# A change to a kernel

A Trainium2 kernel in raw Bass. Each change is traced through the code before it is run; then its result is given, and at the end why.

## The inputs

From the reference program:

~~~python
D_MODEL = 1024
BATCH = 1
SEQ = 256
DEPTH = 2
CTX_LEN = 256
GRID_W = 64
N_MIXERS = 4
Q_BLOCK = 128
ROPE_THETA = 10000.0
NORM_EPS = 1e-6
N_MOD = 9
D_FF = 2816
NEG_INF = -1e30
DA_QK_DIM = 64
DA_HEADS = D_MODEL // (2 * DA_QK_DIM)
DA_V_DIM = 2 * DA_QK_DIM
DA_QKV = 2 * DA_HEADS * 2 * DA_QK_DIM + DA_HEADS * DA_V_DIM
GA_HEAD_DIM = 128
GA_HEADS = D_MODEL // GA_HEAD_DIM
GA_KV_HEADS = 2
MLA_HEADS = 16
MLA_Q_RANK = 256
MLA_KV_RANK = 128
MLA_NOPE_DIM = 64
MLA_ROPE_DIM = 32
MLA_V_DIM = 64
SWA_HEAD_DIM = 64
SWA_HEADS = D_MODEL // SWA_HEAD_DIM
SWA_KV_HEADS = 2
WINDOW = 128
BAND = Q_BLOCK + 2 * WINDOW
DEPTH_2 = 1
HEAD_DIM = 64
DSA_GROUPS = ((128, 1), (512, 4), (2048, 16))
DSA_HEADS_PER_GROUP = 4
DSA_HEADS = DSA_HEADS_PER_GROUP * len(DSA_GROUPS)
MOBA_HEADS = 8
MOBA_BLOCK = 256
MOBA_TOPK = 3
MOBA_Q_CHUNK = 64
D_FF_2 = ((8 * D_MODEL // 3 + 127) // 128) * 128
DSA_WIDTH = DSA_HEADS * HEAD_DIM
MOBA_WIDTH = MOBA_HEADS * HEAD_DIM
EPS = 1e-6
NEG = -1e30
def setup_inputs(seed=0):
    out = dict(first_inputs(seed))
    for name, value in second_inputs(seed + 1).items():
        if name != "x":
            out[name + "_2"] = value
    return out
def setup_inputs(seed=0):
    import zlib
    import numpy as np
    out = dict(_drawn_inputs(seed))
    spreads = {}
    factors = {'da_subln': 4.321,
     'ga_q_norm': 8.0,
     'ga_k_norm': 8.0,
     'norm_ffn1_2': 8.0,
     'norm_mix_2': 8.0,
     'norm_ffn2_2': 23.447,
     'norm_final_2': 8.123}
    for name, (base, spread) in spreads.items():
        noise = np.random.default_rng([zlib.crc32(name.encode()), seed]).standard_normal(out[name].shape)
        drawn = base * np.exp(spread * noise) if base else spread * noise
        out[name] = __import__('jax').numpy.asarray(drawn.astype(out[name].dtype))
    for name, factor in factors.items():
        out[name] = (out[name] * factor).astype(out[name].dtype)
    return out
~~~

## The kernel

This version passes the check below. Parts that the changes do not touch are left out, as marked.

~~~python
import numpy as np
import concourse.bass as bass
import concourse.mybir as mybir
D = 1024
CH = D // 128
CTX, SEQ = 256, 256
TOK = CTX + SEQ
FULL, LAT = slice(0, TOK), slice(CTX, TOK)
DFF = 2816
FCH = DFF // 128
EPS = 1e-6
MASKED = -1e30
GRID_W = 64
# ... lines 14 to 19 stand in the diff
DSA_GROUPS = ((128, 1), (512, 4), (2048, 16))
DSA_HPG = 4
MOBA_HEADS, HEAD64 = 8, 64
LAMBDA_INIT = 0.2
MODS = 9 * CH
# ... lines 25 to 28 left out
COL = {}
# ... lines 30 to 32 left out
    COL[_name] = _at
    _at += _n
NCOL = _at
# ... lines 36 to 41 left out
def sub_blocks():
    spec = [("ffn", FULL, FULL, 0, 0), ("da", FULL, FULL, 0, 1), ("ffn", FULL, FULL, 0, 2),
            ("ffn", FULL, FULL, 1, 0), ("ga", FULL, LAT, 1, 1), ("ffn", LAT, LAT, 1, 2),
            ("ffn", LAT, LAT, None, 0), ("b2", LAT, LAT, None, 1), ("ffn", LAT, LAT, None, 2)]
    ada, at = {}, ADA_FIRST
    for n, body in ((0, (FCH - ADA_FREE) // 2), (2, (FCH - ADA_FREE) // 2), (3, None)):
        out_tiles = sum(ADA_OUT) if body is not None else 0
        body = body if body is not None else (2 * MODS - at) // 4
        ada[n] = (at, body, out_tiles)
# ... lines 51 to 62 stand in the diff
        sums += len(halves(tok_out))
# ... lines 64 to 69 stand in the diff
        out.append(b)
    cols = [TW] * t
    for b in out:
        if b["kind"] == "ffn":
            cols[b["t_out"]:b["t_out"] + 3 * CH] = [128 * (k1 - k0) for k0, k1 in out_parts("ffn")] * CH
# ... lines 75 to 91 left out
def mixer_plan(kind, t0):
# ... lines 93 to 138 left out
    order, turns, ropes, norms, clock, pending = [], 0, 0, 0, 0, []
    heads = done = 0
    def add(op, x):
# ... lines 142 to 158 left out
        u["blocks"] = [(g, kt) for g in range(len(u["set"]["v"])) for kt in range(u["tiles"])]
# ... lines 160 to 168 left out
        it, _, k1 = part
# ... lines 170 to 173 left out
        op, it, _ = pending.pop(n)
# ... lines 175 to 178 left out
        for n, (_, _, due) in enumerate(pending):
# ... lines 180 to 188 left out
    def parts(s):
# ... lines 190 to 203 left out
    for part in lead:
# ... lines 205 to 211 left out
        last = sets[-1]["s"]
# ... lines 213 to 239 left out
        for part in mine[:third]:
# ... lines 241 to 247 left out
        for part in mine[third:2 * third]:
# ... lines 249 to 265 left out
        for part in mine[2 * third:]:
# ... lines 267 to 274 left out
def build(nc, A):
    F32, F32R = mybir.dt.float32, mybir.dt.float32r
    ACT, ALU, AX = mybir.ActivationFunctionType, mybir.AluOpType, mybir.AxisListType
    BLOCKS, COLS = sub_blocks()
# ... lines 279 to 294 left out
    take, _ = region(H0)
    h = take("h", [CH, TOK])
    take, _ = region(U0)
    u_hi, u_lo = take("u_hi", [CH, TOK], F32R), take("u_lo", [CH, TOK], F32R)
    take, _ = region(U0)
    y = take("y", [CH, TOK])
    take, _ = region(U0)
    final = take("final", [CH, SEQ])
    take, _ = region(GU0)
    gu_hi, gu_lo = take("gu_hi", [FCH, TOK], F32R), take("gu_lo", [FCH, TOK], F32R)
    take, _ = region(GU0 + 4 * TOK * 4)
    first_a = take("first_a", [7, D])
    take, _ = region(GU0 + FCH * TOK * 4)
    first_b = take("first_b", [9, D])
    take, _ = region(U0)
    sq_first = take("sq_first", [CH, TOK])
    take, _ = region(U0 + CH * TOK * 4)
    lam_t = take("lam_t", [2, DA_QK])
    take, _ = region(GU0 + (FCH - ADA_FREE) * TOK * 4)
    ada_hi = take("ada_hi", [2, D])
    take, _ = region(GU0 + (2 * FCH - ADA_FREE) * TOK * 4)
    ada_lo = take("ada_lo", [2, D])
    take, _ = region(U0 + CH * TOK * 4)
    ada_out = take("ada_out", [ADA_SLOTS, D])
    take, _ = region(GU0)
# ... lines 320 to 339 left out
    take, _ = region(MIX0 - (2 * SEQ + 2 * 768 + 2 * 768 + 2048) * 4)
    sig_a, sig_b, mg = take("sig_a", [2, SEQ]), take("sig_b", [2, SEQ]), take("mg", [2, SEQ])
    take, _ = region(RING0)
    w_raw, w_hi = take("w_raw", [RING, TW]), take("w_hi", [RING, TW], F32R)
    take, _ = region(RING0)
# ... lines 345 to 347 left out
    col = take("col", [NCOL])
    mcol = take("mcol", [2, 2 * MODS])
    a_col, g_col = take("a_col", [12, CH]), take("g_col", [12, CH])
    ones = take("ones", [128])
    rstd = take("rstd", [TOK])
    sqsum = rstd
    sq = take("sq", [2, TOK])
    s_up = sq
    ada_sum = take("ada_sum", [2, 2])
    silu_c, silu_t = take("silu_c", [2, D]), take("silu_t", [CH, 2])
    stat = take("stat", [4, 8])
    small = take("small", [16])
    assert at[0] <= nc.sbuf_usable_end, at[0] - nc.sbuf_usable_end
    psum = nc.alloc_psum_tensor("psum", [128, 8, 512], F32)
    PVB, SUMS, RSTD = 2, 6, 7
# ... lines 363 to 368 left out
    sem = nc.alloc_semaphore
    raw_landed = [sem(f"raw_landed{i}") for i in range(RING)]
    ada_landed = [sem(f"ada_landed{i}") for i in range(ADA_SLOTS)]
    hi_ready, lo_ready, tile_used = sem("hi_ready"), sem("lo_ready"), sem("tile_used")
    cond_in, tables_in, consts_in, dist_in = sem("cond_in"), sem("tables_in"), sem("consts_in"), sem("dist_in")
    h_in = [sem("h_low_in"), sem("h_high_in")]
    set_up = sem("set_up")
    silu_c_ready, ada_dot, m_done, coefs = sem("silu_c_ready"), sem("ada_dot"), sem("m_done"), sem("coefs")
    silu_t_ready, scale_step = sem("silu_t_ready"), sem("scale_step")
    scale_in, shift_in = [sem(f"scale_in{c}") for c in range(CH)], [sem(f"shift_in{c}") for c in range(CH)]
    first_sq, first_sum, first_rstd = sem("first_sq"), sem("first_sum"), sem("first_rstd")
    shift_sum, shift_ready = sem("shift_sum"), sem("shift_ready")
    lam_sum, lam_exp, lam_ready, lam_step = sem("lam_sum"), sem("lam_exp"), sem("lam_ready"), sem("lam_step")
# ... lines 382 to 387 stand in the diff
    y_evac, ysq_ready, yacc_ready, yss_ready = sem("y_evac"), sem("ysq_ready"), sem("yacc_ready"), sem("yss_ready")
    sqsum_zero, ymul_ready = sem("sqsum_zero"), sem("ymul_ready")
    out_ready, out_done = sem("out_ready"), sem("out_done")
    MS = {}
    for kind in ("da", "ga", "b2"):
        MS[kind] = {name: sem(f"{kind}_{name}") for name in (
# ... lines 394 to 396 left out
    sig_ready, gate_part, gate_sum, mhi_ready, merged_ready = (sem("sig_ready"), sem("gate_part"), sem("gate_sum"),
                                                               sem("mhi_ready"), sem("merged_ready"))
    PAIR0, ADA0 = 2, 2
    def conds(b):
        if b["layer"] is None:
            return [(b["tok"], None)]
        both = [(slice(0, CTX), 2 * b["layer"] + 1), (LAT, 2 * b["layer"])]
        return [x for x in both if b["tok"] in (FULL, x[0])]
# ... lines 405 to 410 left out
    def first_tile(n):
        return first_a[:, n, :] if n < 7 else first_b[:, n - 7, :]
    def u_count(b, p, c):
        return 2 * c + p + 1 if b["n"] == 0 else CH * (b["up"] + p) + c + 1
    def other(tok):
# ... lines 416 to 424 stand in the diff
    def sq_of(c, tok):
# ... lines 426 to 431 stand in the diff
        j, tok, _ = b["pieces"][i]
        if b["split"] and tok == LAT:
            splits = [x for x in BLOCKS if x["split"] and x["n"] < b["n"]]
            return lat_done, sum(len(tail_of(x, LAT)) for x in splits) + tail_of(b, LAT).index(i) + 1
        parts = len(out_parts(b["kind"]))
# ... lines 437 to 442 left out
    def pair_bank(m):
        return PAIR_BANKS[m % 3]
# ... lines 445 to 469 left out
    def pv_bank(kind, s, tok=LAT):
# ... lines 471 to 487 left out
    def _(sp):
# ... lines 489 to 496 left out
        def load(src, t):
            if t >= RING:
                sp.wait_ge(tile_used, t - RING + 1)
            sp.dma_start(w_raw[:, t % RING, 0:COLS[t]], src).then_inc(raw_landed[t % RING], 16)
# ... lines 501 to 505 left out
        sp.dma_start(col[:, :], A["columns"]).then_inc(consts_in, 16)
# ... lines 507 to 512 left out
        for b in BLOCKS:
            t0 = b["t_body"]
            if b["kind"] == "ffn":
# ... lines 516 to 519 left out
                if body_steps and t0:
                    sp.wait_ge(tile_used, t0)
# ... lines 522 to 527 left out
                for j in range(CH):
# ... lines 529 to 531 left out
                    if out_tiles and j < len(ADA_OUT):
                        sp.wait_ge(tile_used, b["t_out"])
                        sp.wait_ge(m_done, first)
                        for x in range(sum(ADA_OUT[:j]), sum(ADA_OUT[:j + 1])):
                            load_ada("output", first + x, x % ADA_SLOTS)
            elif b["kind"] == "b2":
                load_whole(A["b2_qkv"], t0, 0, RING)
                sp.wait_ge(tile_used, t0)
# ... lines 540 to 549 left out
        for half in range(2):
            sp.wait_ge(out_ready, 4 * half + 4)
            c = slice(4 * half, 4 * half + 4)
            sp.dma_start(A["out"][:, c, :], final[:, c, :]).then_inc(out_done, 16)
        sp.wait_ge(out_done, 32)
    @block.gpsimd
    def _(pool):
# ... lines 557 to 563 stand in the diff
            last.then_inc(lo_ready, 1)
        def rests(t, end):
            for n in range(t, end):
                rest(n)
        rests(0, N_TILES)
    @block.scalar
    def _(act):
        logs = [0]
        scalar = nc.scalar
        def head(t):
            slot, cols = t % RING, COLS[t]
            act.wait_ge(raw_landed[slot], 16 * (t // RING + 1))
            scalar.activation(w_hi[:, slot, 0:cols], w_raw[:, slot, 0:cols], ACT.Copy).then_inc(hi_ready, 1)
        def tile_done(t):
            act.wait_ge(tile_used, t + 1)
        made = [0]
        def heads_to(t):
            while made[0] <= min(t, N_TILES - 1):
                head(made[0])
                made[0] += 1
        def refill(t):
            heads_to(t + AHEAD)
        def rstd_of(out, ss, scale, ready, freed=None, log=None):
# ... lines 587 to 595 left out
            scalar.activation(out, log, ACT.Exp, scale=-0.5).then_inc(ready, 1)
        act.wait_ge(cond_in, 16)
        scalar.preload_act_table_set(SILU_SET)
        scalar.activation(silu_t[:, :, :], silu_t[:, :, :], ACT.Silu).then_inc(silu_t_ready, 1)
# ... lines 600 to 608 left out
        def rstd_h(nb, p, tok):
            act.wait_ge(hss_ready, nb["np"] + p + 1)
            total, kept = psum[:, RSTD, tok], rstd[:, tok]
            out, log = (kept, total) if nb.get("raw") else (total, kept)
            rstd_of(out, psum[:, SUMS, tok], 1.0 / D, rstd_h_ready, log=log)
        def rstd_y(b, p, tok):
            act.wait_ge(yss_ready, b["gp"] + p + 1)
            rstd_of(psum[:, SUMS, tok], psum[:, SUMS, tok], 1.0 / D, rstd_y_ready, log=rstd[:, tok])
# ... lines 617 to 623 stand in the diff
                scalar.activation(u_hi[:, c, tok], v1[:, c % 4, tok], ACT.Copy).then_inc(uhi_ready, 1)
            else:
                (_, m), = conds({**nb, "tok": tok})
                scalar.activation(u_hi[:, c, tok], v1[:, c % 4, tok], ACT.Identity, bias=shift_of(nb, m, c))\
                      .then_inc(uhi_ready, 1)
        def first_norm(b):
            heads_to(0)
            act.wait_ge(consts_in, 32)
            scalar.activation(silu_c[:, :, :], silu_c[:, :, :], ACT.Silu).then_inc(silu_c_ready, 1)
# ... lines 633 to 639 left out
            for c in range(CH):
                act.wait_ge(shift_sum, c + 1)
                bias = COL["ada_b"] + c
                scalar.activation(mcol[:, :, c:c + 1], psum[:, SUMS + c % 2, 0:2].rearrange("p (c o) -> p c o", o=1),
                                  ACT.Identity, bias=col[:, bias:bias + 1]).then_inc(shift_ready, 1)
                act.wait_ge(shift_ready, c + 1)
                for p, tok in enumerate(halves(FULL)):
                    u_high(b, p, tok, c)
                heads_to(min(c + 2, 5))
# ... lines 649 to 656 stand in the diff
            def at(point):
                i = late_piece(b, point)
                if i is not None:
                    piece_square(b, i)
                if b["split"] and point in HEADS_AT:
# ... lines 662 to 682 left out
        def ffn_body(b):
            tok, f, t0 = b["tok"], b["f"], b["t_body"]
            scalar.preload_act_table_set(SILU_SET)
            for m in range(FCH):
                gate, up, j = t0 + 2 * m, t0 + 2 * m + 1, m % 2
# ... lines 688 to 700 stand in the diff
            t_end = b["t_out"] + b["out_tiles"]
            if b["split"]:
                mine = [i for i in range(len(pieces)) if i not in tail_of(b, halves(FULL)[1])]
                for i in mine:
                    j, tok, _ = pieces[i]
# ... lines 706 to 710 left out
                    for p in range(len(parts)):
                        t = b["t_out"] + len(parts) * j + p
                        tile_done(t)
                        if p == len(parts) - 1:
                            piece_square(b, i)
# ... lines 716 to 721 stand in the diff
                    tile_done(t)
                    if b["layer"] is not None and p == len(parts) - 1:
                        piece_square(b, i)
                    refill(t)
                if b["layer"] is None:
# ... lines 727 to 729 left out
        def mixer(b):
# ... lines 731 to 733 left out
            scale = {"da": DA_QK ** -0.5, "ga": GA_DIM ** -0.5, "b2": 1.0}[kind]
            normed, last_oss = 0, None
            ss_turn = {}
            def evacuate(x):
# ... lines 738 to 740 left out
                if x["norm"]:
                    if x["sq"] >= 2:
                        act.wait_ge(S["turn_ready"], ss_turn[x["sq"] - 2] + 1)
                    ss_turn[x["sq"]] = x["turn"]
                    scalar.activation(dst, src, ACT.Copy)
                    scalar.activation(n_sq[:, x["sq"] % 2, x["tok"]], src, ACT.Square).then_inc(S["proj_evac"], 1)
                else:
                    s = HEAD64 ** -0.5 if kind == "b2" and x["what"] == "q" else 1.0
                    scalar.activation(dst, src, ACT.Copy, scale=s).then_inc(S["proj_evac"], 1)
                refill(x["t"])
            for op, x, turn in order:
# ... lines 752 to 757 left out
                elif op == "ss":
                    act.wait_ge(S["turn_ready"], turn + 1)
                    if normed:
                        act.wait_ge(S["normed"], normed)
                    normed += 1
                    rstd_of(rs[:, x["tok"]], psum[:, TURN[turn % 2], x["tok"]], 1.0 / GA_DIM, S["rs_ready"], turn_freed(S, turn))
                elif op == "S":
# ... lines 765 to 769 left out
                    for m in range(2 if kind == "da" else 1):
# ... lines 771 to 774 left out
                        scalar.activation(prob[:, U % 2, m * 512:m * 512 + n], src, ACT.Exp,
                                          bias=stat[:, U % 4, 2 + m:3 + m], scale=scale,
                                          accum_out=stat[:, U % 4, 4 + m:5 + m]).then_inc(S["exp_done"], 1)
                elif op == "T":
                    u, a, e = x
                    act.wait_ge(S["turn_ready"], turn + 1)
                    scalar.activation(probT[:, u["U"] % 2, a * 128:e * 128], psum[:, TURN[turn % 2], 0:(e - a) * 128],
                                      ACT.Copy).then_inc(turn_freed(S, turn)[0], 1)
# ... lines 783 to 806 left out
        def gates(b):
            scalar.preload_act_table_set(SIG_SET)
            t0 = b["t_body"] + 30
# ... lines 810 to 828 left out
    def _(dve):
        vec = nc.vector
# ... lines 831 to 833 left out
        vec.memset(ones[:, :], 1.0).then_inc(set_up, 1)
        vec.memset(eps, EPS).then_inc(set_up, 1)
        for c in range(1, CH):
# ... lines 837 to 840 left out
            vec.tensor_tensor(sq_first[:, c, :] if c == CH - 1 else total, sq_first[:, 0, :] if c == 1 else total,
                              sq_first[:, c, :], ALU.add).then_inc(first_sum, 1)
        dve.wait_ge(consts_in, 32)
        for m in range(2):
            l0 = COL["lambda"] + 2 * m * DA_QK
            vec.tensor_tensor_reduce(out=lam_t[:, m, :], in0=col[:, l0:l0 + DA_QK], in1=col[:, l0 + DA_QK:l0 + 2 * DA_QK],
                                     scale=1.0, scalar=0.0, op0=ALU.mult, op1=ALU.add,
# ... lines 848 to 856 left out
        def ada(tile, n, junk):
            dve.wait_ge(m_done, n - 1)
# ... lines 859 to 864 left out
            bias = COL["ada_b"] + n
            vec.tensor_scalar(mcol[:, :, n:n + 1], ada_sum[:, n % 2, :].rearrange("p (c o) -> p c o", o=1),
                              col[:, bias:bias + 1], None, ALU.add).then_inc(m_done, 1)
# ... lines 868 to 870 left out
        def ada_finish(n0, n1):
            dve.wait_ge(m_done, n1)
            for layer in range(2):
                for part in range(3):
                    scale, gate = (MODS * layer + (3 * part + w) * CH for w in (1, 2))
                    pre = COL["norm_g"] + (6 * layer + 2 * part) * CH
                    post = pre + CH
                    for c in range(2):
                        n = 3 * (2 * layer + c) + part
                        if n0 < scale + CH <= n1:
                            vec.scalar_tensor_tensor(out=a_col[:, n, :], in0=mcol[:, c, scale:scale + CH], scalar=1.0,
                                                     in1=col[:, pre:pre + CH], op0=ALU.add, op1=ALU.mult).then_inc(coefs, 1)
                            n_coefs[0] += 1
                        if n0 < gate + CH <= n1:
                            vec.scalar_tensor_tensor(out=g_col[:, n, :], in0=mcol[:, c, gate:gate + CH],
                                                     scalar=1.0 if part == 1 else 0.5, in1=col[:, post:post + CH],
                                                     op0=ALU.mult, op1=ALU.mult).then_inc(coefs, 1)
# ... lines 888 to 897 stand in the diff
            done = (CH - 1) * (nb["np"] + p) + c - 1
            dve.wait_ge(hsq_ready, CH * (nb["np"] + p) + c + 1)
            if c > 1:
                dve.wait_ge(hacc_ready, done)
            total = psum[:, RSTD, tok]
            out = sq_of(c, tok) if c == CH - 1 else total
            vec.tensor_tensor(out, sq_of(0, tok) if c == 1 else total, sq_of(c, tok), ALU.add).then_inc(hacc_ready, 1)
        def v_part(nb, p, tok, c, r=None):
            (_, m), = conds({**nb, "tok": tok})
            vec.scalar_tensor_tensor(out=v1[:, c % 4, tok], in0=h[:, c, tok], scalar=norm_gain(nb, m, c),
                                     in1=psum[:, RSTD, tok] if r is None else r[:, tok],
                                     op0=ALU.mult, op1=ALU.mult).then_inc(v1_ready, 1)
        def u_low(nb, p, tok, c):
# ... lines 911 to 917 stand in the diff
            else:
                last = vec.scalar_tensor_tensor(out=u_lo[:, c, tok], in0=v1[:, c % 4, tok], scalar=shift_of(nb, m, c),
                                                in1=u_hi[:, c, tok].bitcast(F32), op0=ALU.add, op1=ALU.subtract)
            last.then_inc(ulo_ready, 1)
        def residual_mul(b, p, tok, c):
            if c >= 2:
                dve.wait_ge(h_ready, CH * (b["rp"] + p) + c - 1)
            vec.tensor_tensor(psum[:, SUMS + c % 2, other(tok)], y[:, c, tok], psum[:, SUMS, tok], ALU.mult)\
               .then_inc(ymul_ready, 1)
        def residual_add(b, p, tok, c):
            dve.wait_ge(ymul_ready, CH * (b["gp"] + p) + c + 1)
            vec.tensor_tensor(h[:, c, tok], psum[:, SUMS + c % 2, other(tok)], h[:, c, tok], ALU.add).then_inc(h_ready, 1)
        def piece(b, i):
# ... lines 931 to 939 stand in the diff
            last.then_inc(y_evac, 1)
        def transition(b, nb):
            def at(point):
                i = late_piece(b, point)
                if i is not None:
                    piece(b, i)
            for p, tok in enumerate(halves(b["tok_out"])):
                here = at if p == 0 else lambda point: None
                if b["layer"] is not None:
                    dve.wait_ge(rstd_y_ready, b["gp"] + p + 1)
                    dve.wait_ge(y_evac, b["pc"] + tail_of(b, tok)[-1] + 1)
# ... lines 951 to 976 left out
        def first_norm(b):
            one_more, g = stat[:, 0, :], COL["norm_g"]
            bias = COL["ada_b"] + CH
            vec.tensor_scalar(one_more, col[:, bias:bias + CH], 1.0, None, ALU.add).then_inc(scale_step, 1)
# ... lines 981 to 999 left out
            dve.sem_inc(m_done, ADA_FIRST)
            dve.wait_ge(lam_exp, 1)
            vec.tensor_tensor(small[:, 6:7], small[:, 5:6], small[:, 4:5], ALU.subtract).then_inc(lam_step, 1)
            dve.wait_ge(lam_step, 1)
            vec.tensor_scalar(neg_lam, small[:, 6:7], -LAMBDA_INIT, None, ALU.add).then_inc(lam_ready, 1)
        def ffn_body(b):
            tok, f = b["tok"], b["f"]
            n0, first, _ = b["ada"]
            for m in range(FCH):
                j = m % 2
                if m < 2 * first:
                    for x in range(2):
                        slot = (2 * m + x) % ADA_SLOTS
                        ada_tile_in(n0 + 2 * m + x, slot)
                        ada(ada_tile("body", slot), n0 + 2 * m + x, SUMS)
                if m == 2 * first - 1:
                    ada_finish(n0, n0 + 4 * first)
                if b["raw"]:
                    if m == 0:
# ... lines 1019 to 1034 stand in the diff
                vec.tensor_tensor(gu_lo[:, m, tok], s_up[:, j, tok], gu_hi[:, m, tok].bitcast(F32), ALU.subtract)\
                   .then_inc(gu_ready, 1)
        def output(b):
            n, tok = b["n"], b["tok_out"]
            if b["layer"] is None:
                nb = BLOCKS[n + 1] if n + 1 < len(BLOCKS) else END
                weight = 1.0 if b["part"] == 1 else 0.5
                for i, (j, _, bank) in enumerate(b["pieces"]):
                    dve.wait_ge(*piece_end(b, i))
                    vec.scalar_tensor_tensor(out=h[:, j, tok], in0=psum[:, bank, tok], scalar=weight,
                                             in1=h[:, j, tok], op0=ALU.mult, op1=ALU.add).then_inc(h_ready, 1)
                    if j:
                        hacc(nb, 0, LAT, j - 1)
                        if nb.get("raw"):
                            u_low(nb, 0, LAT, j - 1)
# ... lines 1050 to 1055 stand in the diff
            for i, (j, part, _) in enumerate(b["pieces"]):
                if b["split"] and i in tail_of(b, halves(FULL)[1]):
                    continue
                if b["ada"][2] and j < len(ADA_OUT) and part == FULL:
                    for x in range(sum(ADA_OUT[:j]), sum(ADA_OUT[:j + 1])):
# ... lines 1061 to 1065 left out
        def mixer(b):
# ... lines 1067 to 1069 left out
            scale = {"da": DA_QK ** -0.5, "ga": GA_DIM ** -0.5, "b2": 1.0}[kind]
# ... lines 1071 to 1074 left out
            def combine(u):
# ... lines 1076 to 1079 left out
                vec.reciprocal(stat[:, U % 4, 6:6 + maps], stat[:, U % 4, 4:4 + maps]).then_inc(S["recip"], 1)
# ... lines 1081 to 1084 left out
                if kind != "da":
                    vec.tensor_scalar(out, prob[:, U % 2, 0:n], stat[:, U % 4, 6:7], None, ALU.mult).then_inc(S["pc_ready"], 1)
# ... lines 1087 to 1091 left out
                vec.scalar_tensor_tensor(out=out, in0=prob[:, U % 2, 512:512 + n], scalar=stat[:, U % 4, 7:8],
                                         in1=prob[:, U % 2, 0:n], op0=ALU.mult, op1=ALU.add).then_inc(S["pc_ready"], 1)
# ... lines 1094 to 1098 left out
            for op, x, turn in order:
                if op == "ss":
# ... lines 1101 to 1103 left out
                    vec.scalar_tensor_tensor(out=item_stage(x), in0=item_stage(x), scalar=gain, in1=rs[:, x["tok"]],
                                             op0=ALU.mult, op1=ALU.mult).then_inc(S["normed"], 1)
                elif op == "rot":
                    if x["norm"]:
                        dve.wait_ge(S["normed"], x["norm_n"])
# ... lines 1109 to 1112 left out
                    vec.tensor_tensor(rope_b[:, :], psum[:, TURN[turn % 2], 0:SEQ], sin, ALU.mult).then_inc(turn_freed(S, turn)[0], 1)
                    dve.wait_ge(*turn_freed(S, turn))
                    vec.tensor_tensor(latents(x), rope_a[:, :], rope_b[:, :], ALU.add).then_inc(S["qk_ready"], 1)
# ... lines 1116 to 1168 left out
                elif op == "oss":
# ... lines 1170 to 1172 left out
                    vec.tensor_tensor(o_raw[:, tok], o_raw[:, tok], rs[:, tok], ALU.mult).then_inc(S["on_ready"], 1)
# ... lines 1174 to 1176 left out
        def gates(b):
            t0 = b["t_body"] + 30
            for j in range(CH):
                bank = 4 * (j % 2)
                dve.wait_ge(sig_ready, 2 * j + 2)
                dve.wait_ge(tile_used, t0 + 3 * j + 3)
# ... lines 1183 to 1186 left out
                vec.tensor_tensor(mg[:, j % 2, :], sig_a[:, j % 2, :], sig_b[:, j % 2, :], ALU.add).then_inc(gate_sum, 1)
# ... lines 1188 to 1202 left out
        for c in range(CH):
            g = COL["norm2"] + 3 * CH + c
            vec.scalar_tensor_tensor(out=final[:, c, :], in0=h[:, c, LAT], scalar=col[:, g:g + 1], in1=psum[:, RSTD, LAT],
                                     op0=ALU.mult, op1=ALU.mult).then_inc(out_ready, 1)
    @block.tensor
    def _(pe):
        mm = nc.tensor.matmul
        pe.wait_ge(set_up, 2)
        def blocks(slot, out, moving, ks, first=0, start=True, stop=True, ready=None, rest_ready=None):
            for n, k in enumerate(ks):
                if ready is not None:
                    ready(k)
                w = slice((first + n) * 128, (first + n + 1) * 128)
                x_hi, x_lo = moving(k)
                mm(out, w_hi[:, slot, w], x_hi, start=start and n == 0, stop=False)
                mm(out, w_lo[:, slot, w], x_hi, start=False, stop=False)
                if rest_ready is not None:
                    rest_ready(k)
                last = mm(out, w_hi[:, slot, w], x_lo, start=False, stop=stop and n == len(ks) - 1)
            return last
        def split(t):
            pe.wait_ge(lo_ready, t + 1)
# ... lines 1225 to 1234 stand in the diff
            tok = tok or halves(FULL)[p]
            pe.wait_ge(hacc_ready, (CH - 1) * (nb["np"] + p + 1))
            mm(psum[:, SUMS, tok], ones[:, :], sq_of(CH - 1, tok), start=True, stop=True).then_inc(hss_ready, 1)
        def normed(tok):
            return lambda k: (u_hi[:, k, tok], u_lo[:, k, tok])
        def keep_clock(bank, count=8):
            for _ in range(count):
                mm(psum[:, bank, 0:128], ones[:, :], ones[:, :], start=True, stop=True)
        def u_chunk(b, p):
            return {"ready": lambda k: pe.wait_ge(uhi_ready, u_count(b, p, k)),
                    "rest_ready": lambda k: pe.wait_ge(ulo_ready, u_count(b, p, k))}
        def first_phase(b, tiles, extra=()):
            before = BLOCKS[b["n"] - 1] if b["n"] else None
            split = before is not None and before["split"]
            parts = halves(b["tok"])
            waited = set()
            def run(p, t, bank, ks):
# ... lines 1252 to 1258 stand in the diff
                if p == len(parts) - 1:
                    full = [i for i, (_, _, tok) in enumerate(tiles) if tok == b["tok"]]
                    return len(tiles) - n if n == full[-1] else 1
                return 0
            def done(last, count):
                if count:
                    last.then_inc(tile_used, count)
            if before is not None and before["layer"] is None and b["raw"]:
                for a, e in ((0, 2), (2, 4)):
                    for k in range(CH):
                        for t, bank, _ in tiles[a:e]:
                            last = run(0, t, bank, [k])
                            if k == CH - 1:
                                last.then_inc(tile_used, 1)
                return
            for a, e in ((0, 2), (2, 4)):
                if a and split:
                    pe.wait_ge(y_evac, before["pc"] + len(before["pieces"]) - 2)
# ... lines 1277 to 1290 left out
            for n, (t, bank, _) in enumerate(extra):
                if split and n == 0:
                    pe.wait_ge(y_evac, before["pc"] + len(before["pieces"]))
# ... lines 1294 to 1300 left out
            full = [(n, t, bank) for n, (t, bank, tok) in enumerate(tiles) if tok == b["tok"]]
# ... lines 1302 to 1306 left out
            for t, bank, _ in extra:
                run(1, t, bank, range(CH)).then_inc(tile_used, 1)
        def start_phase(b, tiles):
            pe.wait_ge(silu_t_ready, 1)
            pe.wait_ge(first_sum, CH - 1)
            mm(psum[:, SUMS, :], ones[:, :], sq_first[:, CH - 1, :], start=True, stop=True).then_inc(first_sum, 1)
# ... lines 1313 to 1322 left out
            def run(t, bank, tok, k):
# ... lines 1324 to 1327 left out
                if k == CH - 1:
                    last.then_inc(tile_used, 1)
# ... lines 1330 to 1342 left out
        def ffn_body(b):
            tok, t0 = b["tok"], b["t_body"]
            tiles = [(t0 + n, pair_bank(n // 2) + n % 2, tok) for n in range(6)]
            if b["n"] == 0:
                start_phase(b, tiles[:4])
# ... lines 1348 to 1360 stand in the diff
            parts = out_parts(b["kind"])
            if b["kind"] == "ffn":
                ready = lambda k: pe.wait_ge(gu_ready, FCH * b["f"] + k + 1 + PAIR0)
                moving = lambda tok: lambda k: (gu_hi[:, k, tok], gu_lo[:, k, tok])
            elif b["kind"] == "b2":
# ... lines 1366 to 1375 left out
            for i, (j, tok, bank) in enumerate(b["pieces"]):
                early = b["kind"] in ("da", "ga") and j < 2
                prev = bank_before(b, i)
                if prev is not None:
                    if b["layer"] is None:
                        pe.wait_ge(h_ready, CH * b["rp"] + prev + 1)
                    else:
                        pe.wait_ge(y_evac, b["pc"] + prev + 1)
                for p, (k0, k1) in enumerate(parts):
# ... lines 1385 to 1403 left out
                    if not (b["split"] and tok == LAT):
                        last.then_inc(tile_used, 1)
                    elif ends:
                        last.then_inc(lat_done, 1)
        def mixer(b):
# ... lines 1409 to 1424 left out
            for op, x, turn in order:
# ... lines 1426 to 1495 left out
                elif op == "PV":
# ... lines 1497 to 1510 left out
                    for n, (g, kt) in enumerate(x["blocks"]):
                        half = FULL if kind != "da" else LAT if x["qt"] >= 2 else slice(0, CTX)
# ... lines 1513 to 1541 left out
        def gates(b):
            t0 = b["t_body"] + 30
# ... lines 1544 to 1580 left out
def _tables():
# ... lines 1582 to 1602 left out
    parts = []
# ... lines 1604 to 1612 left out
def kernel(**inputs):
    import concourse.bacc as bacc
    from concourse.bass_utils import run_bass_kernel_spmd
    I = {k: np.asarray(v) for k, v in inputs.items()}
    tables, dist, slopes = _tables()
    col = np.concatenate([
# ... lines 1619 to 1656 left out
~~~

## The check

Each version is built for the chip and then run in the instruction-level simulator with its race detector on. The run must end, and the outputs must be finite and agree with the reference within bounds. A version can fail by a data race, a semaphore race, a deadlock, NaN or inf, wrong values, a read of memory that it has not written, or a refusal by the build. The simulator fills memory that was never written with NaN and refuses most reads of bytes that still belong to an earlier tile.

## Change 1, to the kernel above

~~~diff
--- before.py
+++ after.py
@@ -14,6 +14,7 @@
 THETA = 10000.0
 RING = 6
 AHEAD = 4
+SHIFT_COLS = 2
 TW = 1024
 DA_HEADS, DA_QK = 8, 64
 GA_HEADS, GA_KV, GA_DIM = 8, 2, 128
@@ -51,12 +52,12 @@
         at += 4 * body + out_tiles
     assert at == 2 * MODS
     body_tiles = {"ffn": 2 * FCH, "da": 3 * DA_HEADS, "ga": 2 * GA_KV + GA_HEADS, "b2": 30 + 3 * CH}
-    out, t, f, norms, sums, gated, pieces = [], 0, 0, 0, 0, 0, 0
+    out, t, f, norms, sums, gated, pieces, added = [], 0, 0, 0, 0, 0, 0, 0
     for n, (kind, tok_in, tok_out, layer, part) in enumerate(spec):
         b = {"n": n, "kind": kind, "tok": tok_in, "tok_out": tok_out, "layer": layer, "part": part,
              "t_body": t, "t_out": t + body_tiles[kind], "f": f, "ada": ada.get(n, (0, 0, 0)),
-             "np": norms - 2, "up": norms, "rp": sums, "gp": gated, "pc": pieces, "split": tok_out == FULL,
-             "raw": layer is None and kind == "ffn",
+             "np": norms - 2, "up": norms, "rp": sums, "gp": gated, "pc": pieces, "ac": added, "split": tok_out == FULL,
+             "raw": kind == "ffn" and tok_in == LAT, "shifted": kind == "ffn" and tok_in == LAT and layer is not None,
              "vp": sum(len(halves(x["tok"])) for x in out if not x["raw"]), "rn": sum(x["raw"] for x in out),
              "pieces": out_pieces(kind, tok_out)}
         norms += len(halves(tok_in))
@@ -64,6 +65,7 @@
         if layer is not None:
             gated += len(halves(tok_out))
             pieces += len(b["pieces"])
+            added += len(b["pieces"]) - (not b["split"])
         b["out_tiles"] = 3 * CH if kind == "ffn" else CH
         t = b["t_out"] + b["out_tiles"]
         f += kind == "ffn"
@@ -382,6 +384,7 @@
     h_ready, hsq_ready, hacc_ready, hss_ready = sem("h_ready"), sem("hsq_ready"), sem("hacc_ready"), sem("hss_ready")
     lat_done = sem("lat_done")
     ln_done, rstd_h_ready, rstd_y_ready = sem("ln_done"), sem("rstd_h_ready"), sem("rstd_y_ready")
+    shift_hi, shift_lo, bias_in = sem("shift_hi"), sem("shift_lo"), sem("bias_in")
     v1_ready, uhi_ready, ulo_ready = sem("v1_ready"), sem("uhi_ready"), sem("ulo_ready")
     gate_scaled, up_scaled = sem("gate_scaled"), sem("up_scaled")
     silu_ready, g_ready, ghi_ready, gu_ready = sem("silu_ready"), sem("g_ready"), sem("ghi_ready"), sem("gu_ready")
@@ -416,9 +419,20 @@
         return slice(0, CTX) if tok == LAT else LAT
     def v_count(b, p, c):
         return 2 * c + p + 1 if b["n"] == 0 else CH * (b["vp"] + p) + c + 1
-    def plain_gain(b, c):
-        g = COL["norm2"] + b["part"] * CH + c
-        return col[:, g:g + 1]
+    def norm_gain(b, m, c):
+        if m is None:
+            g = COL["norm2"] + b["part"] * CH + c
+            return col[:, g:g + 1]
+        return a_col[:, 3 * m + b["part"], c:c + 1]
+    def raw_gain(b, c):
+        (_, m), = conds({**b, "tok": LAT})
+        return norm_gain(b, m, c)
+    def columns_of(b, tok):
+        return slice(tok.start - SHIFT_COLS, tok.stop) if b["shifted"] else tok
+    def shifts_of(b):
+        n = MODS * b["layer"] + 3 * b["part"] * CH
+        (_, m), = conds(b)
+        return mcol[:, m % 2, n:n + CH].rearrange("p (c o) -> p c o", o=1)
     def shift_of(b, m, c):
         n = MODS * b["layer"] + 3 * b["part"] * CH + c
         return mcol[:, m % 2, n:n + 1]
@@ -426,6 +440,8 @@
         return sq[:, c % 2, tok]
     def tail_of(b, half):
         return [i for i, (_, tok, _) in enumerate(b["pieces"]) if tok == half]
+    def summed(b, i):
+        return b["ac"] + min(i + 1, len(b["pieces"]) - (not b["split"]))
     def bank_before(b, i):
         return max((k for k in range(i) if b["pieces"][k][2] == b["pieces"][i][2]), default=None)
     def piece_end(b, i):
@@ -557,7 +573,7 @@
         def rest(t):
             slot, cols = t % RING, COLS[t]
             pool.wait_ge(hi_ready, t + 1)
-            step = TW // 4 if any(0 <= t - b["t_body"] < RING for b in BLOCKS) else cols
+            step = TW // 4 if any(0 <= t - b["t_body"] < RING + b["raw"] for b in BLOCKS) else cols
             for a in range(0, cols, step):
                 w = slice(a, a + step)
                 last = pool.tensor_tensor(w_lo[:, slot, w], w_raw[:, slot, w], w_hi[:, slot, w].bitcast(F32), ALU.subtract)
@@ -617,7 +633,7 @@
         def u_high(nb, p, tok, c):
             if nb["raw"]:
                 act.wait_ge(h_ready, CH * (nb["np"] + p) + c + 1)
-                scalar.activation(u_hi[:, c, tok], h[:, c, tok], ACT.Identity, scale=plain_gain(nb, c)).then_inc(uhi_ready, 1)
+                scalar.activation(u_hi[:, c, tok], h[:, c, tok], ACT.Identity, scale=raw_gain(nb, c)).then_inc(uhi_ready, 1)
                 return
             act.wait_ge(v1_ready, v_count(nb, p, c))
             if nb["layer"] is None:
@@ -649,8 +665,8 @@
         def piece_square(b, i):
             _, tok, bank = b["pieces"][i]
             act.wait_ge(*piece_end(b, i))
-            if b["pc"] + i >= 2:
-                act.wait_ge(yacc_ready, b["pc"] + i - 1)
+            if b["ac"] + i >= 2:
+                act.wait_ge(yacc_ready, summed(b, i - 2))
             scalar.activation(sq[:, i % 2, tok], psum[:, bank, tok], ACT.Square).then_inc(ysq_ready, 1)
         def transition(b, nb):
             t0 = nb["t_body"] if nb["n"] < len(BLOCKS) else N_TILES
@@ -688,13 +704,20 @@
                 tile_done(gate)
                 if b["raw"]:
                     act.wait_ge(gate_scaled, FCH * b["rn"] + m + 1)
-                    scalar.activation(s_up[:, j, tok], s_up[:, j, tok], ACT.Silu).then_inc(silu_ready, 1)
+                    if b["shifted"]:
+                        act.wait_ge(bias_in, 2 * m + 1)
+                    if b["shifted"]:
+                        scalar.activation(s_up[:, j, tok], s_up[:, j, tok], ACT.Silu, bias=stat[:, m % 4, 0:1]).then_inc(silu_ready, 1)
+                    else:
+                        scalar.activation(s_up[:, j, tok], s_up[:, j, tok], ACT.Silu).then_inc(silu_ready, 1)
                 else:
                     act.wait_ge(gu_ready, FCH * f + m + 1)
                     scalar.activation(s_up[:, j, tok], psum[:, pair_bank(m), tok], ACT.Silu).then_inc(silu_ready, 1)
                 refill(gate)
                 tile_done(up)
                 refill(up)
+                if b["raw"] and m == 0:
+                    heads_to(t0 + 7)
             scalar.preload_act_table_set(EXP_SET)
         def output(b):
             parts, pieces = out_parts(b["kind"]), b["pieces"]
@@ -716,6 +739,10 @@
                         heads_to(min(t + AHEAD, t_end - 1))
                 return
             nb = BLOCKS[b["n"] + 1] if b["n"] + 1 < len(BLOCKS) else END
+            if nb.get("shifted"):
+                act.wait_ge(m_done, 2 * MODS)
+                for x in range(CTX - SHIFT_COLS, CTX):
+                    scalar.activation(u_hi[:, :, x:x + 1], shifts_of(nb), ACT.Copy).then_inc(shift_hi, 1)
             for i, (j, tok, _) in enumerate(pieces):
                 for p in range(len(parts)):
                     t = b["t_out"] + len(parts) * j + p
@@ -888,10 +915,6 @@
                             n_coefs[0] += 1
             if n_coefs[0]:
                 dve.wait_ge(coefs, n_coefs[0])
-        def norm_gain(b, m, c):
-            if m is None:
-                return plain_gain(b, c)
-            return a_col[:, 3 * m + b["part"], c:c + 1]
         def hacc(nb, p, tok, c):
             if c == 0:
                 return
@@ -911,7 +934,7 @@
             (_, m), = conds({**nb, "tok": tok})
             dve.wait_ge(uhi_ready, u_count(nb, p, c))
             if nb["raw"]:
-                last = vec.scalar_tensor_tensor(out=u_lo[:, c, tok], in0=h[:, c, tok], scalar=plain_gain(nb, c),
+                last = vec.scalar_tensor_tensor(out=u_lo[:, c, tok], in0=h[:, c, tok], scalar=raw_gain(nb, c),
                                                 in1=u_hi[:, c, tok].bitcast(F32), op0=ALU.mult, op1=ALU.subtract)
             elif nb["layer"] is None:
                 last = vec.tensor_tensor(u_lo[:, c, tok], v1[:, c % 4, tok], u_hi[:, c, tok].bitcast(F32), ALU.subtract)
@@ -931,9 +954,10 @@
             j, tok, bank = b["pieces"][i]
             dve.wait_ge(*piece_end(b, i))
             dve.wait_ge(ysq_ready, b["pc"] + i + 1)
-            if b["pc"] + i:
-                dve.wait_ge(yacc_ready, b["pc"] + i)
-            vec.tensor_tensor(sqsum[:, tok], sqsum[:, tok], sq[:, i % 2, tok], ALU.add).then_inc(yacc_ready, 1)
+            if b["split"] or i + 1 < len(b["pieces"]):
+                if b["ac"] + i:
+                    dve.wait_ge(yacc_ready, b["ac"] + i)
+                vec.tensor_tensor(sqsum[:, tok], sqsum[:, tok], sq[:, i % 2, tok], ALU.add).then_inc(yacc_ready, 1)
             for part, m in conds({**b, "tok": tok}):
                 gate = g_col[:, 3 * m + b["part"], j:j + 1]
                 last = vec.tensor_scalar(y[:, j, part], psum[:, bank, part], gate, None, ALU.mult)
@@ -1019,16 +1043,25 @@
                         dve.wait_ge(rstd_h_ready, b["np"] + 1)
                     dve.wait_ge(tile_used, b["t_body"] + 2 * m + 1)
                     dve.wait_ge(gu_ready, FCH * f + m - 2 + 1 + PAIR0)
+                    if b["shifted"]:
+                        vec.tensor_copy(stat[:, m % 4, 0:1], psum[:, pair_bank(m), CTX - 1:CTX]).then_inc(bias_in, 1)
                     vec.tensor_tensor(s_up[:, j, tok], psum[:, pair_bank(m), tok], rstd[:, tok], ALU.mult)\
                        .then_inc(gate_scaled, 1)
                     dve.wait_ge(tile_used, b["t_body"] + 2 * m + 2)
                     up = psum[:, pair_bank(m) + 1, tok]
+                    if b["shifted"]:
+                        vec.tensor_copy(stat[:, m % 4, 1:2], psum[:, pair_bank(m) + 1, CTX - 1:CTX]).then_inc(bias_in, 1)
                     vec.tensor_tensor(up, up, rstd[:, tok], ALU.mult).then_inc(up_scaled, 1)
                     dve.wait_ge(up_scaled, FCH * b["rn"] + m + 1)
                 dve.wait_ge(silu_ready, FCH * f + m + 1)
                 dve.wait_ge(tile_used, b["t_body"] + 2 * m + 2)
-                vec.tensor_tensor(s_up[:, j, tok], s_up[:, j, tok], psum[:, pair_bank(m) + 1, tok], ALU.mult)\
-                   .then_inc(g_ready, 1)
+                if b["shifted"]:
+                    dve.wait_ge(bias_in, 2 * m + 2)
+                    vec.scalar_tensor_tensor(out=s_up[:, j, tok], in0=psum[:, pair_bank(m) + 1, tok], scalar=stat[:, m % 4, 1:2],
+                                             in1=s_up[:, j, tok], op0=ALU.add, op1=ALU.mult).then_inc(g_ready, 1)
+                else:
+                    vec.tensor_tensor(s_up[:, j, tok], s_up[:, j, tok], psum[:, pair_bank(m) + 1, tok], ALU.mult)\
+                       .then_inc(g_ready, 1)
                 dve.wait_ge(g_ready, FCH * f + m + 1 + PAIR0)
                 vec.tensor_copy(gu_hi[:, m, tok], s_up[:, j, tok]).then_inc(ghi_ready, 1)
                 dve.wait_ge(ghi_ready, FCH * f + m + 1)
@@ -1050,6 +1083,11 @@
                 if nb.get("raw"):
                     u_low(nb, 0, LAT, CH - 1)
                 return
+            if n + 1 < len(BLOCKS) and BLOCKS[n + 1]["shifted"]:
+                dve.wait_ge(shift_hi, SHIFT_COLS)
+                for x in range(CTX - SHIFT_COLS, CTX):
+                    vec.tensor_tensor(u_lo[:, :, x:x + 1], shifts_of(BLOCKS[n + 1]), u_hi[:, :, x:x + 1].bitcast(F32),
+                                      ALU.subtract).then_inc(shift_lo, 1)
             vec.memset(sqsum[:, tok], 0.0).then_inc(sqsum_zero, 1)
             dve.wait_ge(sqsum_zero, n + 1)
             n1 = b["ada"][0] + 4 * b["ada"][1]
@@ -1225,10 +1263,16 @@
             return t % RING
         def y_sum(b, p):
             tok = halves(b["tok_out"])[p]
-            pe.wait_ge(yacc_ready, b["pc"] + tail_of(b, tok)[-1] + 1)
+            last = tail_of(b, tok)[-1]
+            pe.wait_ge(yacc_ready, summed(b, last))
             if last_norm(b, p):
                 pe.wait_ge(rstd_h_ready, last_norm(b, p))
-            mm(psum[:, SUMS, tok], ones[:, :], sqsum[:, tok], start=True, stop=True).then_inc(yss_ready, 1)
+            if b["split"]:
+                mm(psum[:, SUMS, tok], ones[:, :], sqsum[:, tok], start=True, stop=True).then_inc(yss_ready, 1)
+                return
+            mm(psum[:, SUMS, tok], ones[:, :], sqsum[:, tok], start=True, stop=False)
+            pe.wait_ge(ysq_ready, b["pc"] + last + 1)
+            mm(psum[:, SUMS, tok], ones[:, :], sq[:, last % 2, tok], start=False, stop=True).then_inc(yss_ready, 1)
         def last_norm(b, p):
             return BLOCKS[b["n"] + 1]["np"] + p
         def h_sum(nb, p, tok=None):
@@ -1252,7 +1296,7 @@
                 if p == 0 and t not in waited:
                     waited.add(t)
                     pe.wait_ge(lo_ready, t + 1)
-                half = parts[p]
+                half = columns_of(b, parts[p])
                 return blocks(t % RING, psum[:, bank, half], normed(half), ks, first=ks[0], start=ks[0] == 0,
                               stop=ks[-1] == CH - 1, **u_chunk(b, p))
             def ends(n, p):
@@ -1348,13 +1392,17 @@
             elif tok == FULL:
                 first_phase(b, tiles[:4], tiles[4:])
             else:
+                if b["shifted"]:
+                    pe.wait_ge(shift_hi, SHIFT_COLS)
+                    pe.wait_ge(shift_lo, SHIFT_COLS)
                 first_phase(b, tiles[:4])
                 if b["raw"]:
                     h_sum(b, 0, LAT)
             for m in range(3 if tok == FULL and b["n"] else 2, FCH):
                 pe.wait_ge(g_ready, FCH * b["f"] + m)
                 for n in range(2):
-                    blocks(split(t0 + 2 * m + n), psum[:, pair_bank(m) + n, tok], normed(tok), range(CH)).then_inc(tile_used, 1)
+                    wide = columns_of(b, tok)
+                    blocks(split(t0 + 2 * m + n), psum[:, pair_bank(m) + n, wide], normed(wide), range(CH)).then_inc(tile_used, 1)
             pe.wait_ge(g_ready, FCH * b["f"] + 20 + PAIR0)
         def output(b):
             n = b["n"]
~~~

### Trace

1. Hunks in order.
 - `SHIFT_COLS = 2`.
 - `sub_blocks`: adds `ac`/`added` and `shifted`. `raw` now covers blocks 5, 6 and 8; `shifted` is block 5 only. `vp` and `rn` follow.
 - Three new semaphores: `shift_hi`, `shift_lo`, `bias_in`.
 - Helpers `norm_gain`, `raw_gain`, `columns_of`, `shifts_of`, `summed`.
 - Pool `rest`: quarter steps for one more tile on raw blocks.
 - ACT `u_high`: scale from `raw_gain`.
 - ACT `piece_square`: waits on `summed`.
 - ACT `ffn_body`: Silu with bias from `stat`, and `heads_to(t0 + 7)`.
 - ACT `output`: writes `u_hi` columns 254 and 255.
 - DVE: `u_low` gain; `piece` skips the last add of an unsplit block; `ffn_body` copies two biases into `stat` and uses a three-operand product; `output` writes `u_lo` columns 254 and 255.
 - PE: `y_sum` uses two matmuls; `run` and the body matmuls widen to 254:512; block 5 waits for the shift columns.

2. Arithmetic. The block needs W(h·g·r + s) = r·W(h·g) + W·s. Columns 254 and 255 hold s for each chunk, so PSUM column 255 becomes W·s. The gate is `s_up = psum*rstd`, then `Silu` with bias `stat[:, m % 4, 0:1]`. The up value is (psum·rstd + `stat[...,1:2]`)·s_up. `shifts_of` gives n = 72 + 48 = 120 and m = 2, so it reads `mcol[:, 0, 120:128]`. `shift_of` gives the same base for each c. `raw_gain` gives `a_col[:, 8, c]`, the gain of layer 1, part 2, latents. The values agree.

3. Can the shift columns be overwritten before use? `y` shares U0 with `u_hi`, both with row length TOK. Block 4 has `tok_out` LAT, so `piece` writes `y[:, j, LAT]` only, and the later `u_high` and `u_low` write LAT. `ada_out` shares `u_lo`, but `b["ada"][2]` is 0 for block 4. Columns 254 and 255 therefore survive these writes.

4. Can they be written too early, while the projections of block 4 still read `u_hi`? ACT reaches `output` after `mixer`, where it has evacuated every projection under `S["proj_evac"]`. The exact waits in `evacuate` are left out, but each source bank must be complete before ACT copies it. DVE writes `u_lo` only after `shift_hi` 2, which follows ACT. Mixer buffers in the left-out region lines cannot be checked.

5. Is `mcol` complete? ACT waits `m_done, 2 * MODS` = 144, and `assert at == 2 * MODS` makes block 3 finish it. ACT needs DVE only in block 3, and DVE waits for ACT only at the start of its own block 4 output, so no cycle arises. PE waits `shift_hi` 2 and `shift_lo` 2 before `first_phase`.

6. ACT now reads `a_col`, which DVE wrote. `ada_finish` ends with `dve.wait_ge(coefs, n_coefs[0])`, and later DVE increments `h_ready`, for which `u_high` waits. That orders the read.

7. Does `first_phase` take the right path for block 5? `before` is block 4 with layer 1, so the early return is not taken and the general path runs, as for block 5 into block 6, where the producer also has a layer and the consumer is raw. `h_sum(b, 0, LAT)` then runs after the first tiles. The printed `rstd_h` for raw leaves the result in `rstd[:, LAT]` with the log in bank 7. The left-out transition bodies and main loop cannot be read; nothing printed there names a block number.

8. Widened matmul: output 254:512 is 258 fp32 columns, inside one bank and under the 512 limit the Trainium skill gives for one matmul output. Moving operands are `u_hi`/`u_lo[:, k, 254:512]`, written as F32R by ACT and DVE. The first matmul of each tile has start, so all 258 columns are overwritten first.

9. `bias_in` by hand. m=0: gate copy makes 1, up copy makes 2. ACT waits 1, DVE waits 2 before the product. m=10: 21 and 22. m=21: 43 and 44. Only DVE increments, only in block 5. Slot m % 4 is rewritten at m+4, after DVE has waited `silu_ready` for m, so ACT has read it. DVE's own read ended before `g_ready`, which DVE waits on. Earlier mixer users of `stat` finished before block 4's output.

10. Operands: the product has one PSUM tensor, `s_up` in SBUF and a [P,1] scalar in SBUF. The copies read PSUM and write fp32 SBUF. The Trainium skill allows at most one PSUM tensor input for VectorE, which holds.

11. Bank conflict on reuse: PE writes pair m after `g_ready` FCH·f + m, which with the offset of 2 means product m−3 is done, and that follows both bias copies. The gate bank is read while PE fills the up bank, a different bank. The order holds.

12. Counts of raw blocks: `rn` is 0, 1, 2 for blocks 5, 6, 8. Block 5 increments `gate_scaled` and `up_scaled` 22 times, so block 6 waits 22 + m + 1 correctly. `vp` drops block 5's half, matching its missing `v1_ready` increments.

13. `summed`: blocks 0 to 3 are split, so ac = pc and the old counts return. Let block 4 start at A with 8 pieces. `piece` i=0..6 increments to A+7. `piece_square` i=7 waits A+6, the add of piece 5, which had slot 1. Block 5 has ac = A+7, pc = P+8. i=0 waits A+6, i=1 waits A+7, DVE i=0 waits A+7, all met. i=2 waits A+8, its piece 0.

14. `y_sum`, unsplit: waits `yacc_ready` A+7, matmul of `sqsum`, then `ysq_ready` P+8, matmul of `sq[:, 1, LAT]` with start False. Its bits were set by the first, so it adds. `yss_ready` comes from the second; TensorE completes matmuls in order. Could ACT overwrite `sq` slot 1 first? The next squares need `h_ready`, which needs `rstd_y_ready`, hence `yss_ready`. Could a piece occupy bank SUMS while the first matmul now starts one piece earlier? `out_pieces` is left out, so its banks cannot be read.

15. `sqsum` aliases `rstd`. In block 5 the memset comes after the last `up_scaled` and `silu_ready` waits, so the norm is no longer needed. `rstd_y` writes its log there only after `yss_ready`.

16. `heads_to(t0 + 7)` at m=0: heads t0+6 and t0+7 reuse slots of t0 and t0+1, and `tile_done(up)` has given `tile_used` t0+2. SP's loads need t0+1 and t0+2, already reached. Pool's quarters cover 1024 columns. No cycle follows.

17. A left-out wait on `yacc_ready` still counting with `pc` could hang; none is visible. The riskiest new access is PE reading `u_hi`/`u_lo` columns 254 and 255, closed by `pe.wait_ge(shift_hi, SHIFT_COLS)` and `pe.wait_ge(shift_lo, SHIFT_COLS)`. No printed line gives a fault, so the forecast is a pass, with the remaining doubt in the left-out transitions.

Verdict before the run: it passes the check (chance of passing: 82 in 100).

### Result

The version passed the check.

## Why change 1 passed

A near version failed with a data race:

~~~text
PsumBankConflict: PSUM bank conflict (core 0): Activation READ(psum) and the earlier DVE READ(psum) both use PSUM bank 5, partitions 0-31, and nothing orders them: the earlier instruction is DVE instruction #1779 and engine Activation is only synchronized with DVE instructions through #1775.
[cut]
~~~

From that version to this one:

~~~diff
--- before.py
+++ after.py
@@ -954,6 +954,6 @@
             j, tok, bank = b["pieces"][i]
             dve.wait_ge(*piece_end(b, i))
+            dve.wait_ge(ysq_ready, b["pc"] + i + 1)
             if b["split"] or i + 1 < len(b["pieces"]):
-                dve.wait_ge(ysq_ready, b["pc"] + i + 1)
                 if b["ac"] + i:
                     dve.wait_ge(yacc_ready, b["ac"] + i)
~~~

The change drops the last `sqsum` add of an unsplit block and lets PE sum that square from `sq[:, last % 2, tok]`. The easy mistake is to drop the DVE wait along with the add.

In `piece`, DVE still runs `vec.tensor_scalar(y[:, j, part], psum[:, bank, part], gate, None, ALU.mult)` for that last piece. In `piece_square`, ACT squares the same `psum[:, bank, tok]`. Both engines wait on `piece_end(b, i)`, so that wait releases both and orders neither against the other.

Here `dve.wait_ge(ysq_ready, b["pc"] + i + 1)` stands outside the `if`. The DVE read therefore follows the completed ACT square for every piece.

The near version had this wait inside `if b["split"] or i + 1 < len(b["pieces"]):`, so the last piece of an unsplit block skipped it. Its message names an Activation read and an earlier DVE read of PSUM bank 5 with nothing ordering them. These are likely the ACT square and the DVE gate multiply of that last piece, since the message prints ids and not source lines.

The deciding rule is in the message and also in the Trainium skill's PSUM page: two different engines on one bank and quadrant collide, even when both only read. The chip outcome is not run.

The trace in hindsight. The forecast was right, but the closest risk was never tested. Step 13 followed the counts of `yacc_ready`, and step 14 used `ysq_ready` only for PE's read of `sq`. Neither asked what orders DVE's PSUM read of piece 7 after ACT's square once the add is gone. Step 17 named the shift columns as the riskiest access, while the near version broke in `piece`.

The counts in steps 9, 11, 12 and 13 recompute as written, given the 8 pieces assumed in step 13. Steps 4, 7, 14 and 17 leaned on left-out lines. For the simulator, the pass settles their doubts about mixer buffers, the transition, the banks of `out_pieces` and unseen `yacc_ready` waits.

To carry over. When an add that consumed another engine's result is made conditional, check whether its wait also ordered a later PSUM access in the same function. Two engines that only read one bank and quadrant still need that order.
